# A change to a kernel

A Trainium2 kernel in Tile for eight cores. Each change is traced through the code before it is run; then its result is given, and at the end why.

## The reference

~~~python
import jax, jax.numpy as jnp
from jax import lax
import numpy as np
D_MODEL = 1024
BATCH = 1
SEQ = 2048
DEPTH = 1
CHUNK = 64
N_LEFT_CHUNKS = 8
A_HEADS = 8
A_HEAD_DIM = 64
A_WIDTH = A_HEADS * A_HEAD_DIM
REL_CLIP = 128
R_HEADS = 8
R_KEY_DIM = 64
R_VAL_DIM = 128
R_QK_WIDTH = R_HEADS * R_KEY_DIM
R_V_WIDTH = R_HEADS * R_VAL_DIM
ROPE_BASE = 10000.0
NORM_EPS = 1e-6
GN_EPS = 1e-5
NEG_INF = -1e30
IN_SPLITS = (A_WIDTH, A_WIDTH, A_WIDTH, A_WIDTH, R_QK_WIDTH, R_QK_WIDTH, R_V_WIDTH, R_V_WIDTH, D_MODEL, D_MODEL)
IN_WIDTH = 4 * A_WIDTH + 2 * R_QK_WIDTH + 2 * R_V_WIDTH + 2 * D_MODEL
kernel_name = "hybrid_chunk_attn_retention_gated"
def rms_norm(x, gain):
    xf = x.astype(jnp.float32)
    y = xf * lax.rsqrt(jnp.mean(xf * xf, axis=-1, keepdims=True) + NORM_EPS)
    return (y * gain.astype(jnp.float32)).astype(x.dtype)
def split_columns(proj):
    outs = []
    start = 0
    for width in IN_SPLITS:
        outs.append(proj[..., start:start + width])
        start += width
    return outs
def rotary(x, positions):
    half = x.shape[-1] // 2
    inv_freq = jnp.power(ROPE_BASE, -jnp.arange(half, dtype=jnp.float32) / half)
    ang = positions.astype(jnp.float32)[:, None] * inv_freq[None, :]
    cos = jnp.cos(ang)[None, :, None, :]
    sin = jnp.sin(ang)[None, :, None, :]
    x1 = x[..., :half].astype(jnp.float32)
    x2 = x[..., half:].astype(jnp.float32)
    out = jnp.concatenate([x1 * cos - x2 * sin, x1 * sin + x2 * cos], axis=-1)
    return out.astype(x.dtype)
def chunk_band_attention(q, k, v, rel_bias):
    B, S, H, d = q.shape
    n_chunks = S // CHUNK
    band = (N_LEFT_CHUNKS + 1) * CHUNK
    q_local = jnp.arange(CHUNK)
    p = jnp.arange(band)
    dist = q_local[:, None] + N_LEFT_CHUNKS * CHUNK - p[None, :]
    idx = jnp.clip(dist, -REL_CLIP, REL_CLIP) + REL_CLIP
    bias = rel_bias[:, idx].astype(jnp.float32)
    valid = (jnp.arange(n_chunks)[:, None] - N_LEFT_CHUNKS + p[None, :] // CHUNK) >= 0
    scale = d ** -0.5
    def one_sequence(args):
        qb, kb, vb = args
        qc = qb.reshape(n_chunks, CHUNK, H, d)
        pad = jnp.zeros((N_LEFT_CHUNKS, CHUNK, H, d), kb.dtype)
        kp = jnp.concatenate([pad, kb.reshape(n_chunks, CHUNK, H, d)], axis=0)
        vp = jnp.concatenate([pad, vb.reshape(n_chunks, CHUNK, H, d)], axis=0)
        k_band = jnp.concatenate([kp[i:i + n_chunks] for i in range(N_LEFT_CHUNKS + 1)], axis=1)
        v_band = jnp.concatenate([vp[i:i + n_chunks] for i in range(N_LEFT_CHUNKS + 1)], axis=1)
        s = jnp.einsum('nqhd,nkhd->nhqk', qc, k_band).astype(jnp.float32) * scale + bias[None]
        s = jnp.where(valid[:, None, None, :], s, NEG_INF)
        w = jax.nn.softmax(s, axis=-1).astype(vb.dtype)
        o = jnp.einsum('nhqk,nkhd->nqhd', w, v_band)
        return o.reshape(S, H, d)
    return lax.map(one_sequence, (q, k, v))
def retention_chunkwise(q, k, v, gn_gain):
    B, S, H, dk = q.shape
    dv = v.shape[-1]
    n_chunks = S // CHUNK
    log_gamma = jnp.log1p(-jnp.exp2(-5.0 - jnp.arange(H, dtype=jnp.float32)))
    j = jnp.arange(CHUNK, dtype=jnp.float32)
    intra_decay = jnp.exp(jnp.abs(j[:, None] - j[None, :])[None] * log_gamma[:, None, None])
    cross_decay = jnp.exp((j + 1.0)[None, :] * log_gamma[:, None])
    state_decay = jnp.exp((CHUNK - 1.0 - j)[None, :] * log_gamma[:, None])
    chunk_decay = jnp.exp(CHUNK * log_gamma)
    qc = q.reshape(B, n_chunks, CHUNK, H, dk) * (dk ** -0.5)
    kc = k.reshape(B, n_chunks, CHUNK, H, dk)
    vc = v.reshape(B, n_chunks, CHUNK, H, dv)
    s = jnp.einsum('bnqhd,bnkhd->bnhqk', qc, kc) * intra_decay
    o_intra = jnp.einsum('bnhqk,bnkhe->bnqhe', s, vc)
    kv = jnp.einsum('bnkhd,hk,bnkhe->nbhde', kc, state_decay, vc).astype(jnp.float32)
    def step(state, kv_n):
        return state * chunk_decay[None, :, None, None] + kv_n, state
    _, state_prev = lax.scan(step, jnp.zeros((B, H, dk, dv), jnp.float32), kv)
    o_cross = jnp.einsum('bnqhd,nbhde->bnqhe', qc, state_prev) * cross_decay.T[:, :, None]
    o = (o_intra + o_cross).astype(jnp.float32).reshape(B, S, H, dv)
    mean = jnp.mean(o, axis=-1, keepdims=True)
    var = jnp.mean(jnp.square(o - mean), axis=-1, keepdims=True)
    o = (o - mean) * lax.rsqrt(var + GN_EPS)
    o = o.reshape(B, S, H * dv) * gn_gain.astype(jnp.float32)
    return o.astype(v.dtype)
def setup_float32(seed: int = 0) -> dict:
    key = jax.random.key(0)
    ks = jax.random.split(key, 10)
    x = jax.random.normal(ks[0], (BATCH, SEQ, D_MODEL), jnp.float32)
    norm_gain = 1.0 + 0.01 * jax.random.normal(ks[1], (DEPTH, D_MODEL), jnp.float32)
    w_in = jax.random.normal(ks[2], (DEPTH, D_MODEL, IN_WIDTH), jnp.float32) * D_MODEL ** -0.5
    rel_bias = 0.5 * jax.random.normal(ks[3], (DEPTH, A_HEADS, 2 * REL_CLIP + 1), jnp.float32)
    gn_gain = 1.0 + 0.01 * jax.random.normal(ks[4], (DEPTH, R_V_WIDTH), jnp.float32)
    w_out_attn = jax.random.normal(ks[5], (DEPTH, A_WIDTH, D_MODEL), jnp.float32) * A_WIDTH ** -0.5
    w_out_ret = jax.random.normal(ks[6], (DEPTH, R_V_WIDTH, D_MODEL), jnp.float32) * R_V_WIDTH ** -0.5
    w_out = jax.random.normal(ks[7], (DEPTH, D_MODEL, D_MODEL), jnp.float32) * D_MODEL ** -0.5
    final_gain = 1.0 + 0.01 * jax.random.normal(ks[8], (D_MODEL,), jnp.float32)
    return {"x": x, "norm_gain": norm_gain, "w_in": w_in, "rel_bias": rel_bias,
            "gn_gain": gn_gain, "w_out_attn": w_out_attn, "w_out_ret": w_out_ret,
            "w_out": w_out, "final_gain": final_gain}
def reference_float32(x, norm_gain, w_in, rel_bias, gn_gain, w_out_attn, w_out_ret, w_out, final_gain):
    B, S, _ = x.shape
    positions = jnp.arange(S)
    for l in range(DEPTH):
        h = rms_norm(x, norm_gain[l])
        proj = jnp.einsum('bsd,df->bsf', h, w_in[l])
        q_a, k_a, v_a, g_a, q_r, k_r, v_r, g_r, m_a, m_r = split_columns(proj)
        o_a = chunk_band_attention(q_a.reshape(B, S, A_HEADS, A_HEAD_DIM),
                                   k_a.reshape(B, S, A_HEADS, A_HEAD_DIM),
                                   v_a.reshape(B, S, A_HEADS, A_HEAD_DIM),
                                   rel_bias[l]).reshape(B, S, A_WIDTH)
        branch_a = jnp.einsum('bsf,fd->bsd', o_a * jax.nn.silu(g_a), w_out_attn[l])
        qr = rotary(q_r.reshape(B, S, R_HEADS, R_KEY_DIM), positions)
        kr = rotary(k_r.reshape(B, S, R_HEADS, R_KEY_DIM), positions)
        o_r = retention_chunkwise(qr, kr, v_r.reshape(B, S, R_HEADS, R_VAL_DIM), gn_gain[l])
        branch_r = jnp.einsum('bsf,fd->bsd', o_r * jax.nn.silu(g_r), w_out_ret[l])
        mixed = jax.nn.sigmoid(m_a) * branch_a + jax.nn.sigmoid(m_r) * branch_r
        x = x + jnp.einsum('bsd,de->bse', mixed, w_out[l]).astype(x.dtype)
    return rms_norm(x, final_gain)
_drawn_inputs = setup_float32
def setup_float32(seed=0):
    import zlib
    import numpy as np
    out = dict(_drawn_inputs(seed))
    spreads = {}
    factors = {'norm_gain': 7.951, 'rel_bias': 5.108, 'gn_gain': 8.0, 'final_gain': 5.996}
    for name, (base, spread) in spreads.items():
        noise = np.random.default_rng([zlib.crc32(name.encode()), seed]).standard_normal(out[name].shape)
        drawn = base * np.exp(spread * noise) if base else spread * noise
        out[name] = __import__('jax').numpy.asarray(drawn.astype(out[name].dtype))
    for name, factor in factors.items():
        out[name] = (out[name] * factor).astype(out[name].dtype)
    return out
def setup_inputs():
    return {k: jnp.asarray(v).astype(jnp.bfloat16) for k, v in setup_float32(0).items()}
def reference(**inputs):
    out = reference_float32(**{k: v.astype(jnp.float32) for k, v in inputs.items()})
    return jax.tree.map(lambda v: v.astype(jnp.bfloat16), out)
~~~

## The kernel

This version passes the check below. Parts that the changes do not touch are left out, as marked.

~~~python
from contextlib import ExitStack
import ml_dtypes
import numpy as np
import concourse.bass as bass
import concourse.tile as tile
from concourse import mybir
from concourse.libnrt import PhysicalAddress
from concourse.replica_groups import get_dma_mask_from_physical, logical_to_physical_core_id
F32 = mybir.dt.float32
BF16 = mybir.dt.bfloat16
F16 = mybir.dt.float16
I32 = mybir.dt.int32
AF = mybir.ActivationFunctionType
ALU = mybir.AluOpType
AX = mybir.AxisListType
ENG = mybir.EngineType
BIG = 60000.0
GROUPS = [list(range(8))]
def input_shard_spec():
    return {"x": (None, ("core_a", "core_b", "hbm"), None)}
def _tables():
    h = np.arange(8, dtype=np.float64)
# ... lines 23 to 51 left out
        for half in range(2):
# ... lines 53 to 58 left out
    for r in range(8):
        for s in range(min(r, 7)):
            sw[r, :, s, :] = g128 ** (2 * (r - 1 - s))
    rep = lambda a: np.broadcast_to(a.reshape(1, 128, -1), (8, 128, a.size // 128))
    blobf = np.concatenate([rot, rep(kd), rep(g128), sw.reshape(8, 128, 28)], axis=2)
    eye = np.eye(128)
    blobh = np.concatenate([eye[::-1], 2 * eye, dmat.reshape(128, 1024), qd.reshape(128, 512)], axis=1)
    krows = np.broadcast_to(krows.reshape(8, 7, 3, 1, 256), (8, 7, 3, 8, 256)).reshape(8, 7, 6144)
    qrows = np.broadcast_to(qrows.reshape(7, 1, 256), (7, 8, 256)).reshape(7, 2048)
    return dict(
        krows=krows.astype(np.float16), qrows=qrows.astype(np.float16),
        blobf=np.ascontiguousarray(blobf.astype(np.float32)),
        blobh=blobh.astype(np.float16), ident=eye.astype(np.float16),
    )
def _peer(arm, rank):
    base = arm.logical - arm.logical % 8
    node = int(arm) // 128
    phys = logical_to_physical_core_id(base + rank, node % 4, trn_type="TRN2")
    return phys
def kernel(tc: tile.TileContext, ins: dict, outs: list) -> None:
    nc = tc.nc
    T = {n: nc.inline_tensor(a, name="tab_" + n) for n, a in _tables().items()}
    x, w_in = ins["x"], ins["w_in"]
    out = outs[0]
    pid = nc.partition_id()
    def send_to(cc, arm, rank, dst, src, sem):
        phys = _peer(arm, rank)
        mask = get_dma_mask_from_physical(arm.pa.phys % 128, phys % 128)
        pa = PhysicalAddress.from_phys(phys)
        cc.remote_dma(dst, src, remote_sem=sem, pid=pa.pnc, routing_id=arm.pa.rid, dma_engine_mask=mask)
        return bin(mask).count("1")
    def send_16(cc, arm, rank, dst, src, sem):
        mask = get_dma_mask_from_physical(arm.pa.phys % 128, _peer(arm, rank) % 128)
        if bin(mask).count("1") == 16:
            return send_to(cc, arm, rank, dst, src, sem)
        n = src.shape[-1] // 2
        return send_to(cc, arm, rank, dst[:, :n], src[:, :n], sem) + send_to(cc, arm, rank, dst[:, n:], src[:, n:], sem)
    with ExitStack() as es:
        P = lambda n, b=1: es.enter_context(tc.tile_pool(name=n, bufs=b))
        const = P("const")
        wring = P("wring", 8)
        main = P("main")
        work = P("work", 2)
        one = P("one", 1)
        psA = es.enter_context(tc.psum_pool(name="psA", bufs=2))
        psT = es.enter_context(tc.psum_pool(name="psT", bufs=1))
        psS = es.enter_context(tc.psum_pool(name="psS", bufs=1))
        psP = es.enter_context(tc.psum_pool(name="psP", bufs=2))
        psO = es.enter_context(tc.psum_pool(name="psO", bufs=1))
        dram = es.enter_context(tc.tile_pool(name="dram", bufs=1, space=bass.MemoryType.DRAM))
        es.enter_context(tc.manual_schedule(engines={ENG.PE, ENG.SP}))
        pace = dram.tile([32, 2], BF16, name="pace")
        loaded = []
        def new_w(shape=(128, 8, 512), name="w"):
            if len(loaded) >= 2:
                n = len(loaded)
                nc.sync.dma_start(out=pace[n:n + 1, :], in_=loaded[n - 2])
            t = wring.tile(list(shape), BF16, name=name, tag="w")
            loaded.append(t[127:128, shape[1] - 1, shape[2] - 2:shape[2]])
            return t
        wz = work.tile([128, 512], F16, name="wz", tag="pP")
        nc.vector.memset(wz[:], 0.0)
        wps = psA.tile([128, 512], F32, name="wps", tag="mm")
        for _ in range(14):
            nc.tensor.matmul(wps[:], lhsT=wz[:, 0:128], rhs=wz[:], start=True, stop=True)
        def load_w(src, kt):
            t = new_w()
            nc.sync.dma_start(out=t[:, :kt, :], in_=src)
            return t
        def win(c0):
            return w_in[0, :, c0:c0 + 512].rearrange("(kt p) c -> p kt c", p=128)
        def load_win(c0):
            return load_w(win(c0), 8)
        xt = main.tile([128, 2, 1024], BF16, name="xt")
        ident = const.tile([128, 128], F16, name="ident")
        gain8 = const.tile([16, 128], BF16, name="gain8")
        rel = const.tile([8, 257], BF16, name="rel")
        blobf = const.tile([128, 296], F32, name="blobf")
        blobh = const.tile([128, 1792], F16, name="blobh")
        Kaug = main.tile([71, 3, 8, 256], F16, name="Kaug")
        Qaug = main.tile([71, 8, 256], F16, name="Qaug")
        nc.sync.dma_start(out=xt[:, 0, :], in_=x[0, 0:128, :])
        nc.sync.dma_start(out=ident[:], in_=T["ident"][:, :])
        nc.sync.dma_start(out=xt[:, 1, :], in_=x[0, 128:256, :])
        nc.sync.dma_start(out=gain8[0:8, :], in_=ins["norm_gain"][0, :].rearrange("(kt p) -> kt p", p=128))
        nc.sync.dma_start(out=gain8[8:16, :], in_=ins["gn_gain"][0, :].rearrange("(kt p) -> kt p", p=128))
        wv = new_w()
        for hf in range(2):
            nc.sync.dma_start(out=wv[:, 4 * hf:4 * hf + 4, :], in_=win(1024)[:, 4 * hf:4 * hf + 4, :])
        nc.sync.dma_start(out=rel[:], in_=ins["rel_bias"][0, :, :])
        gain32 = const.tile([128, 16], F32, name="gain32")
        E = const.tile([8, 384], BF16, name="E")
        nc.gpsimd.tensor_copy(E[:, 0:256], rel[:, 1:257])
        nc.gpsimd.tensor_copy(E[:, 256:384], rel[:, 256:257].to_broadcast([8, 128]))
        Eh = const.tile([8, 128], F16, name="Eh")
        nc.gpsimd.tensor_copy(Eh[:], E[:, 256:384])
        pg = psP.tile([128, 16], F32, name="pgain", tag="st")
        nc.tensor.matmul(pg[:], lhsT=gain8[:], rhs=ident[0:16, 0:16], start=True, stop=True)
        nc.scalar.activation(gain32[:], pg[:], AF.Copy)
        wk = load_win(512)
        Ed = dram.tile([8, 384], BF16, name="Ed")
        nc.sync.dma_start(out=Ed[:], in_=E[:])
        Ehd = dram.tile([8, 128], F16, name="Ehd")
        nc.sync.dma_start(out=Ehd[:], in_=Eh[:])
        nc.sync.dma_start(out=Qaug[64:71, :, :].rearrange("p h q -> p (h q)"), in_=T["qrows"][:, :])
        nc.sync.dma_start(out=Kaug[64:71, :, :, :].rearrange("p s h k -> p (s h k)"), in_=T["krows"][bass.ds(pid, 1), :, :].rearrange("o p k -> p (o k)"))
        for b in range(2):
            nc.gpsimd.dma_start(out=Qaug[65 + b:66 + b, :, b * 128:(b + 1) * 128], in_=Ehd[:].unsqueeze(0))
        nc.sync.dma_start(out=blobf[:], in_=T["blobf"][bass.ds(pid, 1), :, :].rearrange("o p c -> p (o c)"))
        wkr = load_win(2560)
        BT = const.tile([128, 8, 256], BF16, name="BT")
        src = Ed[:, :]
        nc.sync.dma_start(out=BT[:], in_=bass.AP(src.tensor, src.offset, [[1, 128], [384, 8], [1, 256]]))
        wvr = [load_win(3072 + 512 * c) for c in range(2)]
        wq = load_win(0)
        wqr = load_win(2048)
        nc.sync.dma_start(out=blobh[:], in_=T["blobh"][:, :])
        rot = blobf[:, 0:256].rearrange("p (b c) -> p b c", b=2)
        kd = blobf[:, 256:264]
# ... lines 178 to 180 left out
        flip = blobh[:, 0:128]
        ident2 = blobh[:, 128:256]
        dmat = blobh[:, 256:1280].rearrange("p (h q) -> p h q", h=8)
        def rsqrt(dst, v, n):
            y = work.tile([128, 8], F32, name="rs_y")[:, :n]
            t = work.tile([128, 8], F32, name="rs_t")[:, :n]
            nc.vector.tensor_scalar(y.bitcast(I32), v.bitcast(I32), -0.5, float(0x5F3759DF), ALU.mult, ALU.add)
            for it in range(2):
                o = dst if it == 1 else y
                nc.vector.tensor_tensor(t, y, y, ALU.mult)
                nc.vector.scalar_tensor_tensor(t, t, -0.5, v, ALU.mult, ALU.mult)
                nc.vector.scalar_tensor_tensor(o, t, 1.5, y, ALU.add, ALU.mult)
        hTs = [main.tile([128, 4, 256], F16, name="hT%d" % i) for i in range(2)]
        def hT(kt, lo=0, hi=256):
            return hTs[kt // 4][:, kt % 4, lo:hi]
        rstd = const.tile([128, 2], F32, name="rstd")
        def norm(b):
            ss = work.tile([128, 2], F32, name="ss")
            junk = work.tile([128, 2, 512], BF16, name="junk", tag="pP")
            ms = work.tile([128, 1], F32, name="ms")
            if b == 0:
                nc.scalar.activation(junk[:, 0, :], xt[:, b, 0:512], AF.Square, accum_out=ss[:, 0:1])
                nc.vector.scalar_tensor_tensor(junk[:, 1, :], xt[:, b, 512:1024], 1.0, xt[:, b, 512:1024], ALU.mult, ALU.mult, accum_out=ss[:, 1:2])
                nc.vector.tensor_scalar(ms[:], ss[:, 1:2], 1.0 / 1024, 1e-6, ALU.mult, ALU.add)
                nc.vector.scalar_tensor_tensor(ms[:], ss[:, 0:1], 1.0 / 1024, ms[:], ALU.mult, ALU.add)
            else:
                nc.scalar.activation(junk[:], xt[:, b, :], AF.Square, accum_out=ss[:, 0:1])
                nc.vector.tensor_scalar(ms[:], ss[:, 0:1], 1.0 / 1024, 1e-6, ALU.mult, ALU.add)
            rsqrt(rstd[:, b:b + 1], ms[:], 1)
            hn = work.tile([128, 1024], F16, name="hn", tag="mixed", bufs=4)
            nc.vector.tensor_scalar(hn[:], xt[:, b, :], rstd[:, b:b + 1], None, ALU.mult)
            return hn
        def norm_T(b, hn):
            bs = slice(b * 128, (b + 1) * 128)
            for half in range(2):
                pool, tag = ((psT, "tr"), (psO, "o"))[half] if b == 0 else (psP, "st")
                pt = pool.tile([128, 4, 128], F16, name="pt", tag=tag)
# ... lines 218 to 229 left out
        Vwin = main.tile([128, 3, 2, 8, 64], F16, name="Vwin")
        def proj_tok(w, b):
            ps = psA.tile([128, 512], F32, name="psp", tag="mm")
            for kt in range(8):
                nc.tensor.matmul(ps[:], lhsT=hT(kt, b * 128, (b + 1) * 128), rhs=w[:, kt, :], start=(kt == 0), stop=(kt == 7))
            return ps
        def proj_feat(w, m2):
            ps = psA.tile([128, 2, 256], F32, name="psf", tag="mm")
            for i in range(2):
                m = 2 * m2 + i
                for kt in range(8):
                    nc.tensor.matmul(ps[:, i, :], lhsT=w[:, kt, m * 128:(m + 1) * 128], rhs=hT(kt), start=(kt == 0), stop=(kt == 7))
            return ps
# ... lines 243 to 247 left out
        for m2 in range(2):
# ... lines 249 to 252 left out
        with tc.collective(replica_groups=GROUPS, shared_outs=[Kaug[0:64, 0:2, :, :], Vwin[:, 0:2, :, :, :]], sems=1, alternate_barrier_sems=True) as cc:
            (rv,) = cc.sems
            for arm in tc.SwitchCoreId([ENG.Pool], n=256):
                r = arm.logical % 8
                inc = 0
                for t, flat in ((Vwin[:], "p b h d -> p (b h d)"), (Kaug[0:64, :, :, :], "p h k -> p (h k)")):
                    for d in (1, 2):
                        dst, src = t[:, 2 - d].rearrange(flat), t[:, 2].rearrange(flat)
                        inc += send_16(cc, arm, (r + d) % 8, dst, src, rv)
            cc.wait_inc(rv, inc, acquire=[Kaug[0:64, 0:2, :, :], Vwin[:, 0:2, :, :, :]])
        qk_tok = main.tile([128, 2, 2, 512], F16, name="qk_tok")
        def rope(ps, b, which):
            v = ps[:].rearrange("p (h d) -> p h d", h=8)
            t1 = work.tile([128, 8, 64], F32, name="t1", tag="t1")
            nc.vector.tensor_tensor(t1[:], v, rot[:, b, 0:64].unsqueeze(1).to_broadcast([128, 8, 64]), ALU.mult)
            t2 = work.tile([128, 8, 64], F32, name="t2", tag="t2")
            for hf in range(2):
                nc.vector.tensor_tensor(
                    t2[:, :, 32 * hf:32 * hf + 32], v[:, :, 32 - 32 * hf:64 - 32 * hf],
                    rot[:, b, 64 + 32 * hf:96 + 32 * hf].unsqueeze(1).to_broadcast([128, 8, 32]), ALU.mult)
            nc.gpsimd.tensor_tensor(
                qk_tok[:, b, which, :].rearrange("p (h d) -> p h d", h=8), t1[:], t2[:], ALU.add)
        for b in range(2):
            rope(proj_tok(wkr, b), b, 1)
        kw = main.tile([128, 2, 512], F16, name="kw")
# ... lines 278 to 282 left out
        vr = main.tile([128, 2, 1024], F16, name="vr")
# ... lines 284 to 287 left out
        KV0 = main.tile([128, 4, 128], F32, name="KV0")
        Csend = main.tile([128, 4, 128], BF16, name="Csend")
        gK = main.tile([128, 4, 128], F32, name="gK")
        def q_feat(m2):
            ps = proj_feat(wq, m2)
            for half in range(2):
                sl = slice(64 * half, 64 * half + 64)
                nc.scalar.activation(Qaug[0:64, 4 * m2 + half:4 * m2 + 4:2, :], ps[sl, :, :], AF.Copy, scale=0.125)
        q_feat(0)
        for b in range(2):
            for p2 in range(2):
                pool, tag = (psP, "st") if b == 0 else ((psT, "tr"), (psO, "o"))[p2]
                ps = pool.tile([128, 2, 256], F32, name="pskv", tag=tag)
# ... lines 301 to 313 left out
        Call_t = main.tile([128, 8, 512], BF16, name="Call", tag="ct")
        Call = Call_t[:]
        with tc.collective(replica_groups=GROUPS, shared_outs=[Call], sems=1) as cc:
            (rv,) = cc.sems
            inc = cc.remote_dma_broadcast_einops(Call, Csend[:].rearrange("p a e -> p (a e)"), remote_sem=rv, repeat="R p f -> S p R f")
            cc.wait_inc(rv, inc, acquire=[Call])
        q_feat(1)
        for b in range(2):
            rope(proj_tok(wqr, b), b, 0)
        ga = main.tile([128, 2, 512], F16, name="ga")
        gr = main.tile([128, 2, 1024], F16, name="gr")
        thms = {}
        def gate(ps, dst):
            th = work.tile([128, 512], F32, name="th", tag="th")
            nc.scalar.activation(th[:], ps[:], AF.Tanh, scale=0.5)
            nc.vector.scalar_tensor_tensor(dst, th[:], 1.0, ps[:], ALU.add, ALU.mult)
        def fillers():
            def steps(w, b, ps):
                for kt in range(8):
                    nc.tensor.matmul(ps[:], lhsT=hT(kt, b * 128, (b + 1) * 128), rhs=w[:, kt, :], start=(kt == 0), stop=(kt == 7))
                    yield
            for kind, col in (("ga", 1536), ("gr", 4096), ("gr", 4608)):
                w = load_win(col)
                for b in range(2):
                    ps = psA.tile([128, 512], F32, name="psp", tag="mm")
# ... lines 339 to 344 left out
            thm = thms[0] = main.tile([128, 2, 8, 256], BF16, name="thm", tag="ct")
            for c, which in ((0, 0), (0, 1), (1, 0), (1, 1)):
                w = load_win(5120 + 1024 * which + 512 * c)
                for m2 in range(2):
                    ps = psA.tile([128, 2, 256], F32, name="psf", tag="mm")
# ... lines 350 to 357 left out
        def fill(n):
            for _ in range(n):
                if next(fgen, "end") == "end":
                    return False
            return True
        go = [main.tile([128, 1536], F16, name="go%d" % b) for b in range(2)]
        recs, pPs, pTs = {}, {}, {}
        def at_S(b, h):
            sp = psS.tile([128, 1024], F32, name="sp", tag="s")
# ... lines 367 to 377 left out
            nm = work.tile([128, 1], F32, name="nm")
            nc.vector.tensor_reduce(nm[:], sp[:, 0:640], AX.X, ALU.max, negate=True)
            sm = work.tile([128, 1], F32, name="sme")
            pP = pPs[b, h] = work.tile([128, 640], F16, name="pP", tag="pP")
            nc.scalar.activation(pP[:], sp[:, 0:640], AF.Exp, bias=nm[:], accum_out=sm[:])
            rec = recs[b, h] = work.tile([128, 1], F32, name="rec", bufs=4)
            nc.vector.reciprocal(rec[:], sm[:])
        def at_T(b, h):
            tp = psP.tile([128, 5, 128], F16, name="tp", tag="st")
            for kb in range(5):
                nc.tensor.transpose(tp[:, kb, :], pPs[b, h][:, kb * 128:(kb + 1) * 128], ident[:])
            pT = pTs[b, h] = work.tile([128, 5, 128], F16, name="pT", tag="pT")
            if h % 2:
                nc.vector.tensor_copy(pT[:], tp[:])
            else:
                nc.scalar.activation(pT[:], tp[:], AF.Copy)
        def at_O(b, h):
            op = psO.tile([128, 64], F32, name="op", tag="o")
            for kb in range(5):
                nc.tensor.matmul(op[:], lhsT=pTs[b, h][:, kb, :], rhs=Vwin[:, (b + kb) // 2, (b + kb) % 2, h, :], start=(kb == 0), stop=(kb == 4))
            hs = slice(64 * h, 64 * h + 64)
            nc.vector.scalar_tensor_tensor(go[b][:, hs], op[:], recs[b, h][:], ga[:, b, hs], ALU.mult, ALU.mult)
        St = main.tile([128, 2, 4, 2, 128], BF16, name="St")
        qbd = main.tile([128, 2, 4, 2, 128], F16, name="qbd")
        nc.gpsimd.memset(St[:], 0.0)
        nc.gpsimd.memset(qbd[:], 0.0)
        acc = main.tile([128, 4, 128], F32, name="acc")
        for s in range(7):
            dst = acc if s == 0 else work.tile([128, 4, 128], F32, name="sacc", tag="t1")
# ... lines 407 to 409 left out
        for half in range(2):
            sl = slice(64 * half, 64 * half + 64)
            nc.gpsimd.tensor_copy(St[sl, 0, :, half, :], acc[sl, :, :])
            t = work.tile([128, 4, 128], F32, name="st1", tag="t1")
            nc.gpsimd.tensor_tensor(t[sl, :, :], acc[sl, :, :], g128[sl, :].unsqueeze(2).to_broadcast([64, 4, 128]), ALU.mult)
            nc.gpsimd.tensor_tensor(St[sl, 1, :, half, :], t[sl, :, :], KV0[sl, :, :], ALU.add)
        def retention(b):
            tq = psT.tile([128, 8, 128], F16, name="tq", tag="tr")
            for w in range(2):
                for pr in range(4):
                    nc.tensor.transpose(tq[:, 4 * w + pr, :], qk_tok[:, b, w, pr * 128:(pr + 1) * 128], ident[:])
            kT = work.tile([128, 4, 128], F16, name="kT")
            nc.scalar.activation(kT[:], tq[:, 4:8, :], AF.Copy)
            for half in range(2):
                sl = slice(64 * half, 64 * half + 64)
                nc.scalar.activation(qbd[sl, b, :, half, :], tq[sl, 0:4, :], AF.Copy)
            qwT = work.tile([128, 4, 128], F16, name="qwT")
            nc.vector.tensor_tensor(qwT[:], tq[:, 0:4, :], qd, ALU.mult)
            yield
            prs = []
            for hg in range(2):
                sp = psP.tile([128, 4, 128], F32, name="rs", tag="st")
                for i in range(2):
                    pr = 2 * hg + i
                    nc.tensor.matmul(sp[:, 2 * i:2 * i + 2, :], lhsT=kT[:, pr, :], rhs=qbd[:, b, pr, :, :], start=True, stop=True)
                pr_ = work.tile([128, 4, 128], F16, name="pr_")
                nc.vector.tensor_tensor(pr_[:], sp[:], dmat[:, 4 * hg:4 * hg + 4, :], ALU.mult)
                prs.append(pr_)
                yield
            for hg in range(2):
                op = psT.tile([128, 4, 128], F32, name="ro", tag="tr")
                for i in range(2):
                    pr = 2 * hg + i
                    nc.tensor.matmul(op[:, 2 * i:2 * i + 2, :], lhsT=qwT[:, pr, :], rhs=St[:, b, pr, :, :], start=(i == 0), stop=False, skip_group_check=True)
                for i in range(4):
                    h = 4 * hg + i
                    nc.tensor.matmul(op[:, i, :], lhsT=prs[hg][:, i, :], rhs=vr[:, b, h * 128:(h + 1) * 128], start=False, stop=True, skip_group_check=True)
                oc = work.tile([128, 4, 128], F32, name="oc", tag="t2")
                nc.scalar.activation(oc[:], op[:], AF.Copy)
                st6 = work.tile([128, 4, 6], F32, name="st6")
                mv = work.tile([128, 4, 2], F32, name="mv")
                for i in range(4):
                    nc.vector.bn_stats(st6[:, i, :], oc[:, i, :])
                for i in range(4):
                    nc.vector.bn_aggr(mv[:, i, :], st6[:, i, :])
                vv = work.tile([128, 4], F32, name="vv")
                nc.vector.tensor_scalar(vv[:], mv[:, :, 1], 4.0, 4e-5, ALU.mult, ALU.add)
                rs = work.tile([128, 4], F32, name="rsd")
                rsqrt(rs[:], vv[:], 4)
                nb = work.tile([128, 4], F32, name="nb")
                nc.vector.scalar_tensor_tensor(nb[:], mv[:, :, 0], -1.0, rs[:], ALU.mult, ALU.mult)
                orn = work.tile([128, 4, 128], F16, name="orn")
                for i in range(4):
                    nc.gpsimd.tensor_scalar(orn[:, i, :], oc[:, i, :], rs[:, i:i + 1], nb[:, i:i + 1], ALU.mult, ALU.add)
                nc.gpsimd.tensor_tensor(
                    go[b][:, 512 + 512 * hg:1024 + 512 * hg], orn[:].rearrange("p h e -> p (h e)"),
                    gr[:, b, 512 * hg:512 * hg + 512], ALU.mult)
                yield
        goT = [one.tile([128, 12, 128], F16, name="goT%d" % b) for b in range(2)]
        mT = [None, None]
        outw = {}
        def load_out():
            nc.sync.dma_start(out=fg[:], in_=ins["final_gain"][:].partition_broadcast(128))
            woa_t = new_w((128, 4, 1024), "woa")
            nc.sync.dma_start(out=woa_t[:], in_=ins["w_out_attn"][0, :, :].rearrange("(kt p) c -> p kt c", p=128))
            outw["a"] = [woa_t[:, :, c * 512:(c + 1) * 512] for c in range(2)]
            outw["r"] = [load_w(ins["w_out_ret"][0, :, c * 512:(c + 1) * 512].rearrange("(kt p) c -> p kt c", p=128), 8) for c in range(2)]
            outw["o"] = [load_w(ins["w_out"][0, :, c * 512:(c + 1) * 512].rearrange("(kt p) c -> p kt c", p=128), 8) for c in range(2)]
        fg = const.tile([128, 1024], BF16, name="fg")
        outr = out[0, :, :].rearrange("(r b p) d -> b p r d", r=8, b=2)
        def go_T(b, part):
            pool, tag = ((psO, "o"), (psT, "tr"), (psP, "st"))[part]
            pt = pool.tile([128, 4, 128], F16, name="pg", tag=tag)
            for i in range(4):
                f = 4 * part + i
                nc.tensor.transpose(pt[:, i, :], go[b][:, f * 128:(f + 1) * 128], ident[:])
            if part == 0:
                nc.vector.tensor_copy(goT[b][:, 0:4, :], pt[:])
            elif part == 1:
                nc.vector.tensor_tensor(goT[b][:, 4:8, :], pt[:], gain32[:, 8:12].unsqueeze(2).to_broadcast([128, 4, 128]), ALU.mult)
            else:
                for i in range(4):
                    nc.scalar.activation(goT[b][:, 8 + i, :], pt[:, i, :], AF.Copy, scale=gain32[:, 12 + i:13 + i])
        def branch(b, c):
            if c == 0:
                mT[b] = one.tile([128, 8, 128], F16, name="mT%d" % b)
            pa = psA.tile([128, 4, 128], F32, name="pa", tag="mm")
            pr = psA.tile([128, 4, 128], F32, name="prr", tag="mm")
            for ps, lo, n, w in ((pa, 0, 4, outw["a"][c]), (pr, 4, 8, outw["r"][c])):
                for f in range(4):
                    for kt in range(n):
                        nc.tensor.matmul(ps[:, f, :], lhsT=w[:, kt, f * 128:(f + 1) * 128], rhs=goT[b][:, lo + kt, :], start=(kt == 0), stop=(kt == n - 1))
            th = thms[0][:, :, 4 * c:4 * c + 4, b * 128:(b + 1) * 128]
            ta = one.tile([128, 4, 128], F16, name="ta")
            nc.vector.scalar_tensor_tensor(ta[:], th[:, 0], 1.0, pa[:], ALU.add, ALU.mult)
            tr = one.tile([128, 4, 128], F16, name="trr")
            nc.vector.scalar_tensor_tensor(tr[:], th[:, 1], 1.0, pr[:], ALU.add, ALU.mult)
            nc.vector.tensor_tensor(mT[b][:, 4 * c:4 * c + 4, :], ta[:], tr[:], ALU.add)
        yfs, s2s, pys = {}, {}, {}
        rfs = [const.tile([128, 1], F32, name="rf%d" % b) for b in range(2)]
        rfo = const.tile([128, 8], F32, name="rfo")
        def wout(b, c, half):
            if half == 0:
                pys[b, c] = psA.tile([128, 512], F32, name="py", tag="mm")
                if b == 1:
                    nc.tensor.matmul(pys[b, c][:], lhsT=ident2, rhs=xt[:, b, c * 512:(c + 1) * 512], start=True, stop=False)
            py = pys[b, c]
            for kt in range(4 * half, 4 * half + 4):
                nc.tensor.matmul(py[:], lhsT=mT[b][:, kt, :], rhs=outw["o"][c][:, kt, :], start=(kt == 0 and b == 0), stop=(kt == 7))
            if half == 0:
                return
            if c == 0:
                s2s[b] = work.tile([128, 2], F32, name="s2")
                yfs[b] = [work.tile([128, 512], F32 if b == 0 else BF16, name="yf", tag=t) for t in ("t1", "t2")]
            cs = slice(c * 512, (c + 1) * 512)
            jk = work.tile([128, 512], BF16, name="jk", tag="pT")
            if b == 1:
                nc.vector.scalar_tensor_tensor(yfs[b][c][:], py[:], 0.5, fg[:, cs], ALU.mult, ALU.mult)
                nc.scalar.activation(jk[:], py[:], AF.Square, scale=0.5, accum_out=s2s[b][:, c:c + 1])
            else:
                y = work.tile([128, 512], F32, name="y", tag="th")
                nc.vector.scalar_tensor_tensor(y[:], py[:], 0.5, xt[:, b, cs], ALU.mult, ALU.add)
                nc.scalar.activation(jk[:], y[:], AF.Square, accum_out=s2s[b][:, c:c + 1])
                nc.gpsimd.tensor_tensor(yfs[b][c][:], y[:], fg[:, cs], ALU.mult)
            sm = s2s[b][:, 0:1]
            if c == 0:
                nc.vector.tensor_scalar(sm, sm, 1.0 / 1024, 1e-6, ALU.mult, ALU.add)
            else:
                nc.vector.scalar_tensor_tensor(sm, s2s[b][:, 1:2], 1.0 / 1024, sm, ALU.mult, ALU.add)
                rf = rfs[b]
                rsqrt(rf[:], sm, 1)
                if b == 0:
                    orow = work.tile([128, 1024], BF16, name="orow", tag="mixed", bufs=4)
                    nc.scalar.activation(orow[:, 0:512], yfs[b][0][:], AF.Copy, scale=rf[:])
                    nc.vector.tensor_scalar(orow[:, 512:1024], yfs[b][1][:], rf[:], None, ALU.mult)
                    return orow
        RANKS = (1, 2, 4, 3, 5, 6, 7)
        def inc_of(arm, q):
            return bin(get_dma_mask_from_physical(_peer(arm, q) % 128, arm.pa.phys % 128)).count("1")
        def gather0(cc, sems, orow, og):
            for arm in tc.SwitchCoreId([ENG.Pool, ENG.SP], n=256):
                r = arm.logical % 8
                if r == 0:
                    cc.wait_entry_barrier(synchronizes=shared)
                    nc.sync.dma_start(out=outr[0][:, 0, :], in_=orow[:])
                    for q in RANKS:
                        cc.wait_inc(sems[q - 1], inc_of(arm, q), acquire=[og[q // 4][:, q % 4, :]])
                        nc.sync.dma_start(out=outr[0][:, q, :], in_=og[q // 4][:, q % 4, :])
                else:
                    send_to(cc, arm, 0, og[r // 4][:, r % 4, :], orow[:], sems[r - 1])
        def send1(cc, sems, c, og):
            for arm in tc.SwitchCoreId([ENG.Pool], n=256):
                r = arm.logical % 8
                if r:
                    send_to(cc, arm, 0, og[r // 4][:, r % 4, c * 512:(c + 1) * 512], yfs[1][c][:], sems[r - 1])
        def gather1(cc, sems, og):
            for arm in tc.SwitchCoreId([ENG.Pool, ENG.SP, ENG.DVE], n=256):
                r = arm.logical % 8
                if r == 0:
                    for q in (0,) + RANKS:
                        row = work.tile([128, 1024], BF16, name="row", tag="mixed", bufs=4)
                        if q == 0:
                            for c in range(2):
                                nc.vector.tensor_scalar(row[:, c * 512:(c + 1) * 512], yfs[1][c][:], rfs[1][:], None, ALU.mult)
                        else:
                            cc.wait_inc(sems[q - 1], 3 * inc_of(arm, q), acquire=[og[q // 4][:, q % 4, :], rfo[:, q:q + 1]])
                            nc.vector.tensor_scalar(row[:], og[q // 4][:, q % 4, :], rfo[:, q:q + 1], None, ALU.mult)
                        nc.sync.dma_start(out=outr[1][:, q, :], in_=row[:])
                else:
                    send_to(cc, arm, 0, rfo[:, r:r + 1], rfs[1][:], sems[r - 1])
        ret = [retention(0), retention(1)]
        heads = [(b, h) for b in range(2) for h in range(8)]
        pieces = {t: 0 for t in (4, 5, 6, 8, 9)} | {t: 1 for t in (10, 11, 12, 13, 14)}
        for t in range(16):
            at_S(*heads[t])
            fill(3)
            if t >= 1:
                at_T(*heads[t - 1])
            fill(5 if t == 0 else 2)
            if t in pieces:
                next(ret[pieces[t]], None)
            if t >= 2:
                at_O(*heads[t - 2])
            fill(2)
            if t == 12:
                go_T(0, 0)
                go_T(0, 1)
            if t == 13:
                go_T(0, 2)
        next(ret[1], None)
        load_out()
        ogs = [[wring.tile([128, 4, 1024], BF16, name="og", tag="w") for c in range(2)] for b in range(2)]
        while fill(4):
            pass
        shared = [t[:] for l in ogs for t in l] + [rfo[:]]
        with tc.collective(replica_groups=GROUPS, shared_outs=shared, sems=14, alternate_barrier_sems=True) as cc:
            branch(0, 0)
            at_T(*heads[15])
            at_O(*heads[14])
            branch(0, 1)
            at_O(*heads[15])
            go_T(1, 1)
            go_T(1, 2)
            wout(0, 0, 0)
            go_T(1, 0)
            wout(0, 1, 0)
            wout(0, 0, 1)
            o0 = wout(0, 1, 1)
            gather0(cc, cc.sems[0:7], o0, ogs[0])
            branch(1, 0)
            branch(1, 1)
            wout(1, 0, 0)
            wout(1, 1, 0)
            wout(1, 0, 1)
            send1(cc, cc.sems[7:14], 0, ogs[1])
            wout(1, 1, 1)
            send1(cc, cc.sems[7:14], 1, ogs[1])
            gather1(cc, cc.sems[7:14], ogs[1])
~~~

## The check

Each version is built for the chip and then run in the instruction-level simulator with its race detector on. The run must end, and the outputs must be finite and agree with the reference within bounds. A version can fail by a data race, a semaphore race, a deadlock, NaN or inf, wrong values, a read of memory that it has not written, or a refusal by the build. The simulator fills memory that was never written with NaN and refuses most reads of bytes that still belong to an earlier tile. Tile gives a tile its slot at its first write; tiles of one tag take their slots in the order in which the code first writes them, while other ready work may be reordered; a deadlock over slots is found when the kernel is built.

## Change 1, to the kernel above

~~~diff
--- before.py
+++ after.py
@@ -135,7 +135,7 @@
         rel = const.tile([8, 257], BF16, name="rel")
         blobf = const.tile([128, 296], F32, name="blobf")
         blobh = const.tile([128, 1792], F16, name="blobh")
-        Kaug = main.tile([71, 3, 8, 256], F16, name="Kaug")
+        Kaug = main.tile([128, 7182], F16, name="Kaug", tag="kaug")[0:71, 0:6144].rearrange("p (s h k) -> p s h k", s=3, h=8)
         Qaug = main.tile([71, 8, 256], F16, name="Qaug")
         nc.sync.dma_start(out=xt[:, 0, :], in_=x[0, 0:128, :])
         nc.sync.dma_start(out=ident[:], in_=T["ident"][:, :])
@@ -506,43 +506,72 @@
             nc.vector.scalar_tensor_tensor(tr[:], th[:, 1], 1.0, pr[:], ALU.add, ALU.mult)
             nc.vector.tensor_tensor(mT[b][:, 4 * c:4 * c + 4, :], ta[:], tr[:], ALU.add)
         yfs, s2s, pys = {}, {}, {}
-        rfs = [const.tile([128, 1], F32, name="rf%d" % b) for b in range(2)]
-        rfo = const.tile([128, 8], F32, name="rfo")
-        def wout(b, c, half):
+        s4 = const.tile([128, 4], F32, name="s4")
+        sv = const.tile([128, 1], F32, name="sv")
+        rfh = const.tile([128, 1], F32, name="rfh")
+        y0 = const.tile([128, 512], BF16, name="y0")
+        yA = const.tile([128, 256], F32, name="yA")
+        m2i = const.tile([128, 257], I32, name="m2")
+        m2 = m2i[:, 0:256].bitcast(BF16)
+        rf1 = m2i[:, 256:257].bitcast(F32)
+        def wout0(c, half):
             if half == 0:
-                pys[b, c] = psA.tile([128, 512], F32, name="py", tag="mm")
-                if b == 1:
-                    nc.tensor.matmul(pys[b, c][:], lhsT=ident2, rhs=xt[:, b, c * 512:(c + 1) * 512], start=True, stop=False)
-            py = pys[b, c]
+                pys[c] = psA.tile([128, 512], F32, name="py", tag="mm")
+            py = pys[c]
             for kt in range(4 * half, 4 * half + 4):
-                nc.tensor.matmul(py[:], lhsT=mT[b][:, kt, :], rhs=outw["o"][c][:, kt, :], start=(kt == 0 and b == 0), stop=(kt == 7))
+                nc.tensor.matmul(py[:], lhsT=mT[0][:, kt, :], rhs=outw["o"][c][:, kt, :], start=(kt == 0), stop=(kt == 7))
             if half == 0:
                 return
             if c == 0:
-                s2s[b] = work.tile([128, 2], F32, name="s2")
-                yfs[b] = [work.tile([128, 512], F32 if b == 0 else BF16, name="yf", tag=t) for t in ("t1", "t2")]
+                s2s[0] = work.tile([128, 2], F32, name="s2")
+                yfs[0] = [work.tile([128, 512], F32, name="yf", tag=t) for t in ("t1", "t2")]
             cs = slice(c * 512, (c + 1) * 512)
             jk = work.tile([128, 512], BF16, name="jk", tag="pT")
-            if b == 1:
-                nc.vector.scalar_tensor_tensor(yfs[b][c][:], py[:], 0.5, fg[:, cs], ALU.mult, ALU.mult)
-                nc.scalar.activation(jk[:], py[:], AF.Square, scale=0.5, accum_out=s2s[b][:, c:c + 1])
-            else:
-                y = work.tile([128, 512], F32, name="y", tag="th")
-                nc.vector.scalar_tensor_tensor(y[:], py[:], 0.5, xt[:, b, cs], ALU.mult, ALU.add)
-                nc.scalar.activation(jk[:], y[:], AF.Square, accum_out=s2s[b][:, c:c + 1])
-                nc.gpsimd.tensor_tensor(yfs[b][c][:], y[:], fg[:, cs], ALU.mult)
-            sm = s2s[b][:, 0:1]
+            y = work.tile([128, 512], F32, name="y", tag="th")
+            nc.vector.scalar_tensor_tensor(y[:], py[:], 0.5, xt[:, 0, cs], ALU.mult, ALU.add)
+            nc.scalar.activation(jk[:], y[:], AF.Square, accum_out=s2s[0][:, c:c + 1])
+            nc.gpsimd.tensor_tensor(yfs[0][c][:], y[:], fg[:, cs], ALU.mult)
+            sm = s2s[0][:, 0:1]
             if c == 0:
                 nc.vector.tensor_scalar(sm, sm, 1.0 / 1024, 1e-6, ALU.mult, ALU.add)
             else:
-                nc.vector.scalar_tensor_tensor(sm, s2s[b][:, 1:2], 1.0 / 1024, sm, ALU.mult, ALU.add)
-                rf = rfs[b]
+                nc.vector.scalar_tensor_tensor(sm, s2s[0][:, 1:2], 1.0 / 1024, sm, ALU.mult, ALU.add)
+                rf = work.tile([128, 1], F32, name="rf")
                 rsqrt(rf[:], sm, 1)
-                if b == 0:
-                    orow = work.tile([128, 1024], BF16, name="orow", tag="mixed", bufs=4)
-                    nc.scalar.activation(orow[:, 0:512], yfs[b][0][:], AF.Copy, scale=rf[:])
-                    nc.vector.tensor_scalar(orow[:, 512:1024], yfs[b][1][:], rf[:], None, ALU.mult)
-                    return orow
+                orow = work.tile([128, 1024], BF16, name="orow", tag="mixed", bufs=4)
+                nc.scalar.activation(orow[:, 0:512], yfs[0][0][:], AF.Copy, scale=rf[:])
+                nc.vector.tensor_scalar(orow[:, 512:1024], yfs[0][1][:], rf[:], None, ALU.mult)
+                return orow
+        q4 = lambda g: slice(g * 256, (g + 1) * 256)
+        def wout1(g, half):
+            c = g // 2
+            if half == 0:
+                pool, tag = ((psA, "mm"), (psP, "st"))[g % 2]
+                pys[2 + g] = pool.tile([128, 256], F32, name="py", tag=tag)
+                nc.tensor.matmul(pys[2 + g][:], lhsT=ident2, rhs=xt[:, 1, q4(g)], start=True, stop=False)
+            py = pys[2 + g]
+            for kt in range(4 * half, 4 * half + 4):
+                nc.tensor.matmul(py[:], lhsT=mT[1][:, kt, :], rhs=outw["o"][c][:, kt, 256 * (g % 2):256 * (g % 2) + 256], start=False, stop=(kt == 7))
+            if half == 0:
+                return
+            jk = work.tile([128, 256], BF16, name="jk", tag="pT")
+            square = lambda: nc.scalar.activation(jk[:], py[:], AF.Square, scale=0.5, accum_out=s4[:, g:g + 1])
+            if g < 2:
+                nc.vector.scalar_tensor_tensor(y0[:, q4(g)], py[:], 0.5, fg[:, q4(g)], ALU.mult, ALU.mult)
+                square()
+            else:
+                square()
+            if g == 2:
+                nc.vector.scalar_tensor_tensor(yA[:], py[:], 0.5, fg[:, q4(g)], ALU.mult, ALU.mult)
+            if g == 0:
+                nc.vector.tensor_scalar(sv[:], s4[:, 0:1], 1.0 / 1024, 1e-6, ALU.mult, ALU.add)
+            else:
+                nc.vector.scalar_tensor_tensor(sv[:], s4[:, g:g + 1], 1.0 / 1024, sv[:], ALU.mult, ALU.add)
+            if g == 3:
+                rsqrt(rf1, sv[:], 1)
+                nc.vector.tensor_scalar(rfh[:], rf1, 0.5, None, ALU.mult)
+                nc.scalar.activation(m2[:, 0:256], yA[:], AF.Copy, scale=rf1)
+                nc.vector.scalar_tensor_tensor(m2[:, 256:512], py[:], rfh[:], fg[:, q4(g)], ALU.mult, ALU.mult)
         RANKS = (1, 2, 4, 3, 5, 6, 7)
         def inc_of(arm, q):
             return bin(get_dma_mask_from_physical(_peer(arm, q) % 128, arm.pa.phys % 128)).count("1")
@@ -557,26 +586,25 @@
                         nc.sync.dma_start(out=outr[0][:, q, :], in_=og[q // 4][:, q % 4, :])
                 else:
                     send_to(cc, arm, 0, og[r // 4][:, r % 4, :], orow[:], sems[r - 1])
-        def send1(cc, sems, c, og):
+        def send1(cc, sems, c):
             for arm in tc.SwitchCoreId([ENG.Pool], n=256):
                 r = arm.logical % 8
                 if r:
-                    send_to(cc, arm, 0, og[r // 4][:, r % 4, c * 512:(c + 1) * 512], yfs[1][c][:], sems[r - 1])
-        def gather1(cc, sems, og):
+                    dst = og1[:, r - 1, 0:256] if c == 0 else og1[:, r - 1, 256:513]
+                    send_to(cc, arm, 0, dst, y0[:].bitcast(I32) if c == 0 else m2i[:], sems[r - 1])
+        def gather1(cc, sems):
             for arm in tc.SwitchCoreId([ENG.Pool, ENG.SP, ENG.DVE], n=256):
                 r = arm.logical % 8
                 if r == 0:
-                    for q in (0,) + RANKS:
-                        row = work.tile([128, 1024], BF16, name="row", tag="mixed", bufs=4)
-                        if q == 0:
-                            for c in range(2):
-                                nc.vector.tensor_scalar(row[:, c * 512:(c + 1) * 512], yfs[1][c][:], rfs[1][:], None, ALU.mult)
-                        else:
-                            cc.wait_inc(sems[q - 1], 3 * inc_of(arm, q), acquire=[og[q // 4][:, q % 4, :], rfo[:, q:q + 1]])
-                            nc.vector.tensor_scalar(row[:], og[q // 4][:, q % 4, :], rfo[:, q:q + 1], None, ALU.mult)
-                        nc.sync.dma_start(out=outr[1][:, q, :], in_=row[:])
-                else:
-                    send_to(cc, arm, 0, rfo[:, r:r + 1], rfs[1][:], sems[r - 1])
+                    nc.vector.tensor_scalar(y0[:], y0[:], rf1, None, ALU.mult)
+                    nc.sync.dma_start(out=outr[1][:, 0, 0:512], in_=y0[:])
+                    nc.sync.dma_start(out=outr[1][:, 0, 512:1024], in_=m2[:, 0:512])
+                    for q in RANKS:
+                        row = og1[:, q - 1, :]
+                        cc.wait_inc(sems[q - 1], 2 * inc_of(arm, q), acquire=[row])
+                        ahead = row[:, 0:256].bitcast(BF16)
+                        nc.vector.tensor_scalar(ahead, ahead, row[:, 512:513].bitcast(F32), None, ALU.mult)
+                        nc.sync.dma_start(out=outr[1][:, q, :], in_=row[:, 0:512].bitcast(BF16))
         ret = [retention(0), retention(1)]
         heads = [(b, h) for b in range(2) for h in range(8)]
         pieces = {t: 0 for t in (4, 5, 6, 8, 9)} | {t: 1 for t in (10, 11, 12, 13, 14)}
@@ -598,10 +626,11 @@
                 go_T(0, 2)
         next(ret[1], None)
         load_out()
-        ogs = [[wring.tile([128, 4, 1024], BF16, name="og", tag="w") for c in range(2)] for b in range(2)]
+        og0 = [wring.tile([128, 4, 1024], BF16, name="og", tag="w") for c in range(2)]
+        og1 = main.tile([128, 7, 513], I32, name="og1", tag="kaug")
         while fill(4):
             pass
-        shared = [t[:] for l in ogs for t in l] + [rfo[:]]
+        shared = [t[:] for t in og0] + [og1[:]]
         with tc.collective(replica_groups=GROUPS, shared_outs=shared, sems=14, alternate_barrier_sems=True) as cc:
             branch(0, 0)
             at_T(*heads[15])
@@ -610,18 +639,18 @@
             at_O(*heads[15])
             go_T(1, 1)
             go_T(1, 2)
-            wout(0, 0, 0)
+            wout0(0, 0)
             go_T(1, 0)
-            wout(0, 1, 0)
-            wout(0, 0, 1)
-            o0 = wout(0, 1, 1)
-            gather0(cc, cc.sems[0:7], o0, ogs[0])
+            wout0(1, 0)
+            wout0(0, 1)
+            o0 = wout0(1, 1)
+            gather0(cc, cc.sems[0:7], o0, og0)
             branch(1, 0)
             branch(1, 1)
-            wout(1, 0, 0)
-            wout(1, 1, 0)
-            wout(1, 0, 1)
-            send1(cc, cc.sems[7:14], 0, ogs[1])
-            wout(1, 1, 1)
-            send1(cc, cc.sems[7:14], 1, ogs[1])
-            gather1(cc, cc.sems[7:14], ogs[1])
+            for g in range(4):
+                wout1(g, 0)
+            for g in range(4):
+                wout1(g, 1)
+                if g % 2:
+                    send1(cc, cc.sems[7:14], g // 2)
+            gather1(cc, cc.sems[7:14])
~~~

### Trace

1. Hunks in order.
 - `Kaug`: now a `[128, 7182]` F16 tile with tag "kaug" in `main` (one slot), viewed as `[71, 3, 8, 256]`.
 - `wout` becomes `wout0` (block 0, two 512-column groups) and `wout1` (block 1, four 256-column groups). New const tiles are `s4`, `sv`, `rfh`, `y0`, `yA` and `m2i`, and the views `m2`, `rf1`. Group PSUM alternates between psA "mm" and psP "st".
 - `send1`/`gather1`: two sends per peer instead of three, into `og1[:, r - 1, ...]`; the wait is `2 * inc_of`. `rfs`, `rfo` and the `row` tiles go.
 - `ogs` becomes `og0` (two wring slots) and `og1` `[128, 7, 513]` I32, tag "kaug".
 - The tail calls the four groups, with a send after g=1 and g=3.

2. Kaug's shape. 3·8·256 = 6144, which is the slice width. The view keeps 71 partitions, so `Kaug[64:71, :, :, :]`, `Kaug[0:64, 0:2, :, :]` and `t[:, 2 - d].rearrange(flat)` see the same dims as before. Columns 6144 to 7181 and partitions 71 to 127 are never written; does anything read them as Kaug? Every printed use goes through the view, so no. (`at_S` is partly left out; it can only use the name `Kaug`.)

3. Slot sharing. 7182·2 = 14364 bytes, and 7·513·4 = 14364 bytes, so both tiles have one size. Could a peer write `og1` while rank 0 still reads Kaug? Kaug's last possible reader is `at_S(*heads[15])` on PE in the t=15 trip, before the collective is written. `og1` is in `shared`, given to `shared_outs`, so the entry handshake covers its slot as it covers the reused wring slots. Remote writes into Kaug ended under `cc.wait_inc(rv, inc, acquire=[Kaug[0:64, 0:2, :, :], ...])`. Kaug's release needs nothing from the later collective, so no cycle arises.

4. Space. Growth is about 2 KiB for Kaug and 3 KiB for `y0`, `yA`, `m2i`, so a sum is due, from printed tiles.
 - wring: 8·8192 = 65536.
 - main: xt 4096, kaug 14368, Qaug 4096, hT 4096, Vwin 6144, qk_tok 4096, kw 2048, vr 4096, KV0 2048, Csend 1024, gK 2048, ct 8192, ga 2048, gr 4096, go 6144, St 4096, qbd 4096, acc 2048: 78880.
 - const, with small tiles rounded to 32: about 16304.
 - work: pP 4096, mixed 8192, t1, t2 and th 12288, pT 2560, kT, qwT, pr_ and orn 8192, small tiles about 1088: 36416.
 - one: 12288.
 The total is 209424. The Trainium skill's SBUF page gives about 208 KiB usable, 212992 bytes, leaving some 3.5 KiB. Left-out lines may allocate more, so this is fit on the printed lines with a residual risk, not a proof.

5. PSUM. psA 2, psT 1, psS 2, psP 2, psO 1 make 8 banks, unchanged. The loop opens g=0 in psA, g=1 in psP, g=2 in psA, g=3 in psP, four live tiles in two pools of two. The earlier holders are `pa`, `prr` of `branch(1, 1)`, freed by two DVE reads, and psP's `tp`, `pg`, freed by copies that precede. No holder waits for a later PE instruction. Each tile has its own bank, so `start=True` of the `ident2` matmul clears bits of its own group only. Groups interleave across banks, and the other matmuls have `start=False`. g=0: ident2, kt 0–3, later 4–7 with stop at 7. g=3 is alike.

6. Weight columns. For g=2, c=1, columns 0:256 of `outw["o"][1]`; for g=3, 256:512; `xt` and `fg` use `q4(g)`, 512:768 and 768:1024. They agree.

7. Are two engines on one bank at once possible? For g<2, DVE reads `py` and ACT squares it; for g=2 and 3 ACT goes first. Both are recorded accesses of one tile, and Tile serializes same-bank pairs of two engines. Closed. Each VectorE instruction has one PSUM input (`py`), with `fg` from SBUF and `rfh` a pointer scalar, which is legal.

8. The norm. g=0: sv = s4[0]/1024 + 1e-6; g=1, 2, 3 add s4[g]/1024. Squares use scale 0.5 on 2x + 2·mixed, as the old c halves did. At g=3 `rsqrt(rf1, sv[:], 1)` writes column 256 of `m2i` as F32, then `rfh` = 0.5·rf1. `m2[:, 0:256]` = yA·rf1 where yA = 0.5·py·fg; `m2[:, 256:512]` = py·rfh·fg. Both are final. `y0` = 0.5·py·fg lacks rf, which the receiver applies. The extra bf16 rounding is only what the old `yf` had.

9. The same-engine chain sv → rsqrt → rf1 → rfh → m2 carries pointer scalars written just before. The VectorE page warns that DRAIN does not cover such reads. Do they get waits? These are tile accesses, and Tile generates all semaphores for read-after-write, views of one tile included.

10. Sends. c=0: `y0[:].bitcast(I32)` is 256 words, to `og1[..., 0:256]`. c=1: `m2i[:]`, 257 words, to 256:513, which is 257. Writers: `y0` columns by g=0 and 1 before the g=1 send; `m2i` 0:128 words by ACT, 128:256 by DVE, word 256 by rsqrt, all before the g=3 send. No byte is unwritten. Addresses step by 2052 bytes, a multiple of 4.

11. Waits. Each sem in 7..13 has one sender and two sends of `inc_of` each; with 16 engines the count is 32. The DMA page warns that two transfers sharing a semaphore make intermediate values meaningless; the wait is for the full sum, so both landed. No third increment remains, since the `rfo` send was removed with its share of the count.

12. Rank 0 receiver. `ahead` is 512 bf16 elements, scaled in place by word 512 as F32 after `acquire=[row]`; then words 0:512 go out as 1024 bf16. Words 256:512 were final. In-place use overlaps exactly, not shifted, so 2x_2P does not disturb it. Rank 0's own row: `y0` scaled by `rf1`, with `m2` written out. Rank 0 sends no `y0`, so the overwrite meets no remote read there; other ranks do not execute that arm.

13. Slot order in wring: two `og` tiles fewer means fewer slot waits after the last weights. `jk` in "pT" is 512 bytes in a 1280-byte slot. `yfs[0]` takes t1, t2 once. `wout0` keeps the old b=0 arithmetic.

14. Weighing. No fault follows from the printed lines. The riskiest access is the remote write to `og1` over Kaug's bytes; `shared_outs=shared` with `og1[:]` closes it. The remaining doubt is space of about 3.5 KiB against left-out tiles, a build refusal. The forecast is a pass.

Verdict before the run: it passes the check (chance of passing: 77 in 100).

### Result

The version passed the check.

## Why change 1 passed

A near version produced NaN or inf:

~~~text
concourse.bass_interp.WorkerFailure: Worker process crashed during simulation: 2 (exit code 1)
Worker 2 raised bass_rust.NonfiniteError: m2_1966 has 2 nan elements, 0.0030398832684824903%
~~~

From that version to this one:

~~~diff
--- before.py
+++ after.py
@@ -512,6 +512,7 @@
         y0 = const.tile([128, 512], BF16, name="y0")
         yA = const.tile([128, 256], F32, name="yA")
-        m2 = const.tile([128, 514], BF16, name="m2")
-        rf1 = m2[:, 512:514].bitcast(F32)
+        m2i = const.tile([128, 257], I32, name="m2")
+        m2 = m2i[:, 0:256].bitcast(BF16)
+        rf1 = m2i[:, 256:257].bitcast(F32)
         def wout0(c, half):
             if half == 0:
@@ -590,6 +591,6 @@
                 r = arm.logical % 8
                 if r:
-                    dst = og1[:, r - 1, 0:512] if c == 0 else og1[:, r - 1, 512:1026]
-                    send_to(cc, arm, 0, dst, (y0 if c == 0 else m2)[:], sems[r - 1])
+                    dst = og1[:, r - 1, 0:256] if c == 0 else og1[:, r - 1, 256:513]
+                    send_to(cc, arm, 0, dst, y0[:].bitcast(I32) if c == 0 else m2i[:], sems[r - 1])
         def gather1(cc, sems):
             for arm in tc.SwitchCoreId([ENG.Pool, ENG.SP, ENG.DVE], n=256):
@@ -602,6 +603,7 @@
                         row = og1[:, q - 1, :]
                         cc.wait_inc(sems[q - 1], 2 * inc_of(arm, q), acquire=[row])
-                        nc.vector.tensor_scalar(row[:, 0:512], row[:, 0:512], row[:, 1024:1026].bitcast(F32), None, ALU.mult)
-                        nc.sync.dma_start(out=outr[1][:, q, :], in_=row[:, 0:1024])
+                        ahead = row[:, 0:256].bitcast(BF16)
+                        nc.vector.tensor_scalar(ahead, ahead, row[:, 512:513].bitcast(F32), None, ALU.mult)
+                        nc.sync.dma_start(out=outr[1][:, q, :], in_=row[:, 0:512].bitcast(BF16))
         ret = [retention(0), retention(1)]
         heads = [(b, h) for b in range(2) for h in range(8)]
@@ -626,5 +628,5 @@
         load_out()
         og0 = [wring.tile([128, 4, 1024], BF16, name="og", tag="w") for c in range(2)]
-        og1 = main.tile([128, 7, 1026], BF16, name="og1", tag="kaug")
+        og1 = main.tile([128, 7, 513], I32, name="og1", tag="kaug")
         while fill(4):
             pass
~~~

The easiest break is the second send, `m2i[:]`, which carries two kinds of bytes. Words 0 to 255 hold 512 BF16 results; word 256 holds `rf1`, an F32. The new line `m2i = const.tile([128, 257], I32, name="m2")` makes every word an integer, with `m2` and `rf1` as typed views for the compute instructions.

The near version declared `m2` as `[128, 514]` BF16, put `rf1` in columns 512:514 and sent `m2[:]` as BF16. The low half of an F32 is arbitrary mantissa bits, and some such patterns read as a BF16 NaN. The message fits: `m2_1966 has 2 nan elements, 0.0030398832684824903%`, and 2 of 128·514 = 65792 is 0.00304 percent. It names the tile but not the instruction. The percentage is taken over all 514 columns, and the only access in the near version that spans them under BF16 is the send of `m2[:]`. The repair leaves the arithmetic in columns 0 to 511 as it was and passes, so the two NaN patterns lay in the columns that hold `rf1`.

So the message and the repair together show the deciding rule: the simulator tests the values of what is sent under the dtype of the send, whatever the bytes mean. As I32 the payload has no NaN. `row[:, 512:513].bitcast(F32)` restores the scale on rank 0, and `row[:, 0:256].bitcast(BF16)` the data.

A same-dtype copy moves bytes, so the near version would probably have been harmless on a chip (not run).

The trace in hindsight. The forecast rests on steps 3, 10, 11 and 12: slot sharing, sent bytes, counts and receiver. Step 10 saw the send `m2i[:]`, 257 words, and checked who writes them, but never asked why the payload is I32. The danger the near version met, an F32's halves read as BF16, was left untested, and step 14 named the `og1` bytes over Kaug as riskiest instead.

The pass settles the space doubt of step 4 (209424 bytes of about 208 KiB from printed tiles, the rest left out) and step 3's reliance on the partly unseen `at_S`, as far as the build and simulator go.

To carry over. When a change packs an F32 scalar into a BF16 tile that is then sent whole, check the dtype under which the transfer reads it: here the simulator rejected NaN patterns in the halves, and an integer view of the payload avoided that.
